# A change to a kernel

A Trainium2 kernel in Tile. Each change is traced through the code before it is run; then its result is given, and at the end why.

## The inputs

From the reference program:

~~~python
D_MODEL = 1024
BATCH = 1
SEQ = 128
DEPTH = 1
DEC_BATCH = 1
DEC_SEQ = 1024
PAST_LEN = 128
GRID_W = 64
N_HEADS = 8
N_KV_HEADS = 2
HEAD_DIM = 128
GROUP = N_HEADS // N_KV_HEADS
ATTN_WIDTH = N_HEADS * HEAD_DIM
KV_WIDTH = N_KV_HEADS * HEAD_DIM
POOL_WINDOWS = (2, 4, 8, 16)
N_POOL_GROUPS = 4
POOL_GROUP_DIM = 128
POOL_WIDTH = N_POOL_GROUPS * POOL_GROUP_DIM
IN_WIDTH = ATTN_WIDTH + 2 * KV_WIDTH + POOL_WIDTH + 2 * D_MODEL
SPLITS = (ATTN_WIDTH, ATTN_WIDTH + KV_WIDTH, ATTN_WIDTH + 2 * KV_WIDTH,
          ATTN_WIDTH + 2 * KV_WIDTH + POOL_WIDTH, ATTN_WIDTH + 2 * KV_WIDTH + POOL_WIDTH + D_MODEL)
D_FF = 2816
N_MOD = 9
ROPE_THETA = 10000.0
Q_BLOCK = 128
LN_EPS = 1e-6
RMS_EPS = 1e-6
ALPHA = (2.0 * DEPTH) ** 0.25
BETA = (8.0 * DEPTH) ** -0.25
kernel_name = "hybrid_flow_prefix_gqa_pool_macaron"
_drawn_inputs = setup_inputs
def setup_inputs(seed: int = 0) -> dict:
    key = jax.random.key(seed)
    ks = jax.random.split(key, 24)
    f32 = jnp.float32
    def nrm(k, shape, scale):
        return jax.random.normal(k, shape, f32) * scale
    return {
        'x_prompt': nrm(ks[0], (BATCH, SEQ, D_MODEL), 1.0),
        'x_sample': nrm(ks[1], (DEC_BATCH, DEC_SEQ, D_MODEL), 1.0),
        'cache_k': nrm(ks[2], (DEC_BATCH, DEPTH, PAST_LEN, N_KV_HEADS, HEAD_DIM), 1.0),
        'cache_v': nrm(ks[3], (DEC_BATCH, DEPTH, PAST_LEN, N_KV_HEADS, HEAD_DIM), 1.0),
        'c': nrm(ks[4], (DEC_BATCH, D_MODEL), 1.0),
        'c_ctx': nrm(ks[5], (D_MODEL,), 1.0),
        'w_mod': nrm(ks[6], (DEPTH, D_MODEL, N_MOD * D_MODEL), 0.1 * D_MODEL ** -0.5),
        'b_mod': nrm(ks[7], (DEPTH, N_MOD * D_MODEL), 0.01),
        'ln_g': 1.0 + nrm(ks[8], (DEPTH, 3, D_MODEL), 0.02),
        'ln_b': nrm(ks[9], (DEPTH, 3, D_MODEL), 0.02),
        'ffn1_w1': nrm(ks[10], (DEPTH, D_MODEL, 2 * D_FF), D_MODEL ** -0.5),
        'ffn1_w2': nrm(ks[11], (DEPTH, D_FF, D_MODEL), BETA * D_FF ** -0.5),
        'w_in': nrm(ks[12], (DEPTH, D_MODEL, IN_WIDTH), D_MODEL ** -0.5),
        'q_norm_g': 1.0 + nrm(ks[13], (DEPTH, HEAD_DIM), 0.02),
        'k_norm_g': 1.0 + nrm(ks[14], (DEPTH, HEAD_DIM), 0.02),
        'pool_w': nrm(ks[15], (DEPTH, N_POOL_GROUPS, POOL_GROUP_DIM, POOL_GROUP_DIM), POOL_GROUP_DIM ** -0.5),
        'pool_scale': 1.0 + nrm(ks[16], (DEPTH, POOL_WIDTH), 0.1),
        'w_up_attn': nrm(ks[17], (DEPTH, ATTN_WIDTH, D_MODEL), ATTN_WIDTH ** -0.5),
        'w_up_pool': nrm(ks[18], (DEPTH, POOL_WIDTH, D_MODEL), POOL_WIDTH ** -0.5),
        'w_out': nrm(ks[19], (DEPTH, D_MODEL, D_MODEL), BETA * D_MODEL ** -0.5),
        'ffn2_w1': nrm(ks[20], (DEPTH, D_MODEL, 2 * D_FF), D_MODEL ** -0.5),
        'ffn2_w2': nrm(ks[21], (DEPTH, D_FF, D_MODEL), BETA * D_FF ** -0.5),
    }
def setup_inputs(seed=0):
    import zlib
    import numpy as np
    out = dict(_drawn_inputs(seed))
    spreads = {}
    factors = {'cache_k': 8.0,
     'cache_v': 8.0,
     'c': 3.271,
     'b_mod': 3.966,
     'ffn1_w1': 5.971,
     'ffn1_w2': 5.94,
     'q_norm_g': 8.0,
     'k_norm_g': 8.213,
     'pool_w': 3.765,
     'pool_scale': 8.0,
     'w_up_attn': 8.0,
     'w_up_pool': 3.737,
     'w_out': 3.679,
     'ffn2_w1': 5.874,
     'ffn2_w2': 5.878}
    for name, (base, spread) in spreads.items():
        noise = np.random.default_rng([zlib.crc32(name.encode()), seed]).standard_normal(out[name].shape)
        drawn = base * np.exp(spread * noise) if base else spread * noise
        out[name] = __import__('jax').numpy.asarray(drawn.astype(out[name].dtype))
    for name, factor in factors.items():
        out[name] = (out[name] * factor).astype(out[name].dtype)
    return out
~~~

## The kernel

This version passes the check below. Parts that the changes do not touch are left out, as marked.

~~~python
from collections import deque
from contextlib import ExitStack
from functools import partial
import concourse.bass as bass
import concourse.tile as tile
from concourse import mybir
from concourse._compat import with_exitstack
from concourse.masks import make_identity
F32 = mybir.dt.float32
F32R = mybir.dt.float32r
BF16 = mybir.dt.bfloat16
AF = mybir.ActivationFunctionType
ALU = mybir.AluOpType
AX = mybir.AxisListType
P = 128
D = 1024
KC = 8
NF = 22
G = 3
GT = 384
NT = 1152
HD = 128
ALPHA = 2.0 ** 0.25
EPS = 1e-6
SCALE = float(HD) ** -0.5
WINDOWS = (2, 4, 8, 16)
CTX0 = 8
LAT0 = 8 + 128 + 16
PW = LAT0 + 1024 + 8
LAT, CTX = 0, 1
LAG = 3
DVE_KC = (1, 4, 6)
LATE = 3
ORDER = "SSSTVTVTV"
class Layer:
    def __init__(self, tc, a, ctx):
        self.tc, self.nc, self.a = tc, tc.nc, a
        self.side = deque()
        self.n = self.n_op = 0
        ep = ctx.enter_context
        self.const = ep(tc.tile_pool(name="const", bufs=1))
        self.ph = self.xs = self.hs = None
        self.feed = ep(tc.tile_pool(name="feed", bufs=1))
        self.mods = iter(())
        self.ps = ep(tc.tile_pool(name="ps", bufs=8, space=bass.MemoryType.PSUM))
        self.dram = ep(tc.tile_pool(name="dram", bufs=1, space=bass.MemoryType.DRAM))
    def name(self, s):
        self.n += 1
        return f"{s}_{self.n}"
    def add_side(self, gen):
        self.side.append(gen)
    def tick(self, n=1):
        for _ in range(n):
            while self.side:
                try:
                    next(self.side[0])
                    break
                except StopIteration:
                    self.side.popleft()
    def flush(self):
        while self.side:
            self.tick()
    def bank(self):
        return self.ps.tile([P, 512], F32, tag="w", name=self.name("w"))
    def xslot(self, shape=(P, 2, GT)):
        return self.xs.tile(list(shape), F32R, tag="x", name=self.name("x"), bufs=12)
    def qslot(self):
        return self.hs.tile([P, 2, GT], F32, tag="q", name=self.name("q"), bufs=12)
    def kvslot(self, dt=F32R, shape=(P, 2, GT)):
        return self.hs.tile(list(shape), dt, tag="kv", name=self.name("kv"), bufs=12)
    def t(self, shape, tag, dt=F32, bufs=2, pool=None):
        return (pool or self.ph).tile(list(shape), dt, tag=tag, name=self.name(tag), bufs=bufs)
    def split(self, hi, lo, src):
        self.nc.scalar.activation(hi, src, AF.Copy)
        self.nc.vector.tensor_tensor(lo, src, hi.bitcast(F32), ALU.subtract)
    def load(self, out, src):
        self.last_load = self.nc.sync.dma_start(out, src).ins
    def raw_tile(self):
        return self.feed.tile([P, D], F32, tag="raw", name=self.name("raw"), bufs=5)
    def raw(self, src, n=D):
        r = self.raw_tile()[:, :n]
        self.load(r if len(src.shape) == 2 else r.rearrange("p (a b) -> p a b", a=src.shape[1]), src)
        return r
    def weight(self, src, n=D):
        r = self.raw(src, n)
        hi, lo = self.opnd()[:, :n], self.opnd()[:, :n]
        self.split(hi, lo, r)
        return hi, lo
    def mm3(self, out, lhs, rhs, start, stop):
        (lh, ll), (rh, rl) = lhs, rhs
        mm = partial(self.nc.tensor.matmul, skip_group_check=True)
        mm(out, lhsT=lh, rhs=rh, start=start, stop=False)
        mm(out, lhsT=lh, rhs=rl, start=False, stop=False)
        mm(out, lhsT=ll, rhs=rh, start=False, stop=stop)
    def transpose(self, out, src):
        self.nc.tensor.transpose(out, src, self.ident)
    def rows(self, t):
        return slice(t * P, (t + 1) * P)
    def setup(self):
        nc, a, c = self.nc, self.a, self.const
        self.sil_t = c.tile([P, 2, KC], F32, tag="silt", name="silt")
        nc.sync.dma_start(self.sil_t, a["c_t"])
        self.ones = c.tile([1, P], F32, tag="gr", name="ones", bufs=1)
        nc.vector.memset(self.ones, 1.0)
        self.sil = [c.tile([P, D], F32, tag=f"sil{cond}", name=f"sil{cond}") for cond in range(2)]
        nc.scalar.activation(self.sil_t, self.sil_t, AF.Silu)
        self.bmod = c.tile([P, 72], F32, tag="bmod", name="bmod")
        nc.gpsimd.dma_start(self.bmod, a["b_mod"])
        self.ident = c.tile([P, P], F32, tag="ident", name="ident")
        make_identity(nc, self.ident)
        self.mhalf = c.tile([P, 16], F32, tag="mhalf", name="mhalf")
        nc.gpsimd.memset(self.mhalf, -0.5)
        self.mod = c.tile([P, 2, 72], F32, tag="mod", name="mod")
        self.modulators = [c.tile([P, 2, 2, KC], F32, tag=f"md{i}", name=f"md{i}") for i in range(3)]
        dd = lambda s, n: self.dram.tile(list(s), F32, tag=n, name=n)
# ... lines 116 to 121 left out
    def spread(self, cond, rows):
        for h, row in enumerate(rows):
            b = self.bank()
            self.nc.tensor.matmul(b, lhsT=self.ones, rhs=row[:1], start=True, stop=True)
            self.nc.scalar.activation(self.sil[cond][:, h * 512 : (h + 1) * 512], b, AF.Silu)
    def head_chunk(self, src):
        tag = "b2" if self.chunks < 8 else "b1"
        self.chunks += 1
        w = self.pools[tag].tile([P, D], F32, tag=tag, name=self.name("wm"), bufs=12 if tag == "b2" else 8)
        self.load(w if len(src.shape) == 2 else w.rearrange("p (a b) -> p a b", a=src.shape[1]), src)
        return w
    def junk(self):
        if "tmp" in self.pools:
            return self.pools["tmp"].tile([P, D], BF16, tag="tmp", name=self.name("junk"), bufs=6)
        return self.t([P, D], "junk", dt=BF16, bufs=1)
    def mod_block(self, b, src):
        nc = self.nc
        w = self.raw(src)
        for cond in range(2):
            junk = self.junk()
            nc.vector.scalar_tensor_tensor(
                junk, w, 1.0, self.sil[cond], ALU.mult, ALU.mult,
                accum_out=self.mod[:, cond, b : b + 1],
            )
            yield
    def shift_scale(self, i, kind, cond, ks, m):
        b = self.bmod[:, (3 * i + kind) * KC + ks.start : (3 * i + kind) * KC + ks.stop]
        o = self.modulators[i][:, kind, cond, ks]
        if kind == 0:
            self.nc.vector.tensor_tensor(o, m, b, ALU.add)
        else:
            self.nc.vector.scalar_tensor_tensor(o, m, 1.0, b, ALU.add, ALU.add)
    def mod_head(self, kc):
        nc, a = self.nc, self.a
        if kc in DVE_KC:
# ... lines 157 to 167 left out
        acc = self.bank()
# ... lines 169 to 184 left out
    def mod_part(self, part):
# ... lines 186 to 190 left out
        for cond in range(2):
# ... lines 192 to 194 left out
            else:
                gt = c.tile([P, KC], F32, tag="gt", name=self.name("gt"), bufs=2)
# ... lines 197 to 201 left out
                gr = c.tile([KC, P], F32, tag="gr", name=self.name("gr"), bufs=1)
                nc.scalar.activation(gr, b[:KC, :P], AF.Copy)
                nc.gpsimd.dma_start(self.gate_d[i][cond], gr)
        yield
    def modulate(self, slot, src, i, kc, g, m=None):
        m = self.raw_tile()[:, :GT] if m is None else m
        if g == 0:
            self.modulated(m[:, :P], src[:, :P], i, CTX, kc)
            self.modulated(m[:, P:], src[:, P:], i, LAT, kc)
        else:
            self.modulated(m, src, i, LAT, kc)
        self.split(slot[:, 0, :], slot[:, 1, :], m)
    def x_early(self, src, i, out, wait):
        t = lambda tag, n: self.pools["xr"].tile([P, n], F32, tag=tag, name=self.name(tag), bufs=2)
        def load(q):
            r = t("xr", 768)
            self.nc.gpsimd.dma_start(r.rearrange("p (a b) -> p a b", a=3), src[0][:, :, q * 256 : (q + 1) * 256])
            return r
        r = [load(0), load(1)]
        for _ in range(wait):
# ... lines 222 to 233 left out
    def x_from_dram(self, src, i, g, out):
        for q in range(4):
            r = self.raw(src[g][:, :, q * 256 : (q + 1) * 256], 768)
            for k in range(2):
                b = self.bank()
                for t in range(3):
                    self.transpose(b[:, t * P : (t + 1) * P], r[:, t * 256 + k * P : t * 256 + (k + 1) * P])
                s = self.xslot()
                self.modulate(s, b[:, :GT], i, 2 * q + k, g)
                out.append(s)
                yield
    def norm_consts(self, i, pool):
        nc, a = self.nc, self.a
        lg = self.t([P, D], "lg", bufs=1, pool=pool)
        lb = self.t([P, D], "lb", bufs=1, pool=pool)
        with self.tc.issue_after(self.last_load):
            nc.sync.dma_start(lg, a["ln_g"][i].partition_broadcast(P))
            nc.sync.dma_start(lb, a["ln_b"][i].partition_broadcast(P))
        return lg, lb
    def norm_gates(self, i, pool):
        out = []
        for cond in range(2):
            t = self.t([P, D], f"gate{cond}", bufs=1, pool=pool)
            flat = self.gate_d[i][cond].rearrange("k p -> (k p)")
            self.nc.sync.dma_start(t, flat.partition_broadcast(P))
            out.append(t)
        return out
    def residual_norm(self, g, acc, *args):
        for j in range(3):
            yield from self.norm_tile(3 * g + j, (acc[0][j], acc[1][j]), *args)
    def norm_tile(self, t, acc, gates, aff, res_of, dst):
# ... lines 265 to 277 left out
        nc.vector.scalar_tensor_tensor(y, res, ALPHA, y, ALU.mult, ALU.add, accum_out=mu)
        nc.vector.tensor_scalar(mu, mu, -1.0 / D, None, ALU.mult)
        nc.scalar.activation(res, y, AF.Square, bias=mu, accum_out=rs)
        nc.gpsimd.tensor_scalar(rs, rs, 1.0 / D, EPS, ALU.mult, ALU.add)
# ... lines 282 to 288 left out
    def open_pools(self, stack, name, tags):
        tile_pool = lambda t: self.tc.tile_pool(name=f"{name}_{t}", bufs=1, reuse_waits="tile")
        self.pools = {t: stack.enter_context(tile_pool(t)) for t in tags}
        self.ph = None
    def opnd(self):
        self.n_op += 1
        if "op2" in self.pools and self.n_op % 4 == 0:
            return self.pools["op2"].tile([P, 1024], F32R, tag="op2", name=self.name("op"), bufs=2)
        return self.pools["op"].tile([P, 1024], F32R, tag="op", name=self.name("op"), bufs=self.op_bufs)
    def tsum(self):
        return self.pools["ts"].tile([P, 2, 512], F32, tag="ts", name=self.name("ts"), bufs=2)
    def tmp(self):
        return self.pools["tmp"].tile([P, 512], F32, tag="tmp", name=self.name("tmp"), bufs=6)
    def pc(self, dt=F32):
        bufs = 8 if "xm" in self.pools else 12
        return self.pools["pc"].tile([P, 512], dt, tag="pc", name=self.name("pc"), bufs=bufs)
    def xm(self, dt=F32):
        return self.pools["xm"].tile([P, 512], dt, tag="xm", name=self.name("xm"), bufs=4)
    def parted(self, src, tag, bufs):
        t = self.pools[tag].tile([P, 2, 512], F32R, tag=tag, name=self.name(tag), bufs=bufs)
        self.split(t[:, 0, :], t[:, 1, :], src)
        return t[:, 0, :], t[:, 1, :]
    def wide(self, src, n=1024):
        if n == 512:
            o = self.opnd()
            hi, lo = o[:, :512], o[:, 512:]
        else:
            hi, lo = self.opnd(), self.opnd()
        self.split(hi, lo, src)
        return hi, lo
    def flat(self, t):
        return t.rearrange("p a b -> p (a b)")
    def modulated(self, out, src, i, cond, kc):
        md = self.modulators[i]
        self.nc.scalar.activation(
            out, src, AF.Identity, bias=md[:, 0, cond, kc : kc + 1], scale=md[:, 1, cond, kc : kc + 1]
        )
    def piece_place(self, n, kc):
        if n == 0 and kc < 4 and "xm" in self.pools:
            return self.xm()
        if n == 0 and kc >= 4:
            if "b2" not in self.pools:
                return self.raw_tile()[:, :512]
            return self.pools["b2"].tile([P, 512], F32, tag="b2", name=self.name("xp"), bufs=12)
        return self.pc()
    def piece_input(self, n, kc):
        m = self.piece_place(n, kc)
        self.nc.sync.dma_start(m, self.a["x_l"][n, kc])
        self.modulated(m, m, 0, LAT, kc)
        return m
    def piece_dram(self, n, kc):
        r = self.raw(self.x2_d[1 + n][:, :, kc * P : (kc + 1) * P], 512)
        b = self.bank()
        for t in range(4):
            self.transpose(b[:, t * P : (t + 1) * P], r[:, t * P : (t + 1) * P])
        m = self.piece_place(n, kc)
        self.modulated(m, b, 2, LAT, kc)
        return m
    def first_operand(self, piece, kc):
        m = piece(0, kc)
        self.first.append(m)
        self.A["A11" if kc < 4 else "A12"].append(self.parted(m, "ax", 8))
    def open_early(self, right):
        right.close()
        tile_pool = lambda t: self.tc.tile_pool(name=f"up2_{t}", bufs=1, side="right", reuse_waits="tile")
        for t in ("ax", "xm"):
            self.pools[t] = right.enter_context(tile_pool(t))
        self.begin_operands()
        def gen():
            for kc in range(KC):
                self.first_operand(self.piece_dram, kc)
                yield
        self.add_side(gen())
    def begin_operands(self):
        self.first = []
        self.A = {n: [] for n in ("A11", "A12", "A22", "S1", "S2", "S3", "S4")}
    def sum_operands(self, piece, k):
        tt = self.nc.vector.tensor_tensor
        s, r = piece(1, k), piece(1, k + 4)
        tt(s, s, r, ALU.add)
        self.A["S1"].append(self.parted(s, "b1", 8))
        return s, r
    def next_operand(self, k, s, r):
        self.nc.vector.tensor_tensor(s, s, self.first[k], ALU.subtract)
        self.A["S2"].append(self.parted(s, "b1", 8))
    def last_operands(self, k, s, r):
        tt = self.nc.vector.tensor_tensor
        x = self.first[k + 4]
        tt(x, x, s, ALU.subtract)
        self.A["S4"].append(self.parted(x, "b2", 12))
        tt(s, r, s, ALU.subtract)
        self.A["S3"].append(self.parted(s, "b2", 12))
        self.A["A22"].append(self.parted(r, "b2", 12))
    def ctx_x(self, x, i, kcs):
        for kc in kcs:
            m = self.pc()[:, :P]
            self.modulated(m, x[kc], i, CTX, kc)
            ks = slice(kc % 4 * P, (kc % 4 + 1) * P)
            self.split(self.xc[kc // 4][0][:, ks], self.xc[kc // 4][1][:, ks], m)
    def ctx_up(self, b, w, kc, n):
        hi, lo = self.wide(self.raw(w, 2 * n), 2 * n)
        ks = slice(kc % 4 * P, (kc % 4 + 1) * P)
        xh, xl = self.xc[kc // 4]
        for s in range(2):
            ns = slice(s * n, (s + 1) * n)
            self.mm3(b[s][:, :n], (xh[:, ks], xl[:, ks]), (hi[:, ns], lo[:, ns]), kc == 0, kc == KC - 1)
            yield
    def ctx_ffn(self, i, x, w1c, w1t, w2):
        nc = self.nc
        place = self.xm if "xm" in self.pools else self.pc
        self.xc = [(place(F32R), place(F32R)) for _ in range(2)]
        x()
        yield
        acc = None
        for c in range(6):
            n = 256 if c == 5 else 512
            banks = [self.bank(), self.bank()]
            for kc in range(KC):
                yield from self.ctx_up(banks, w1t[kc] if c == 5 else w1c[c, kc], kc, n)
            h = self.pc()
            nc.scalar.activation(h[:, :n], banks[0][:, :n], AF.Silu)
            nc.vector.tensor_tensor(h[:, :n], h[:, :n], banks[1][:, :n], ALU.mult)
            yield
            if acc is None:
                acc = [self.bank(), self.bank()]
            b = self.bank()
            for j in range(n // P):
                self.transpose(b[:, j * P : (j + 1) * P], h[:, j * P : (j + 1) * P])
            hh, hl = self.pc(F32R), self.pc(F32R)
            self.split(hh[:, :n], hl[:, :n], b[:, :n])
            yield
            for j in range(n // P):
                f = 4 * c + j
                js = slice(j * P, (j + 1) * P)
                hi, lo = self.wide(self.raw(w2[f]))
                for d in range(2):
                    ds = slice(d * 512, (d + 1) * 512)
                    self.mm3(acc[d], (hh[:, js], hl[:, js]), (hi[:, ds], lo[:, ds]), f == 0, f == NF - 1)
                    yield
        for d in range(2):
            o = self.pc()
            nc.scalar.activation(o, acc[d], AF.Copy)
            nc.gpsimd.dma_start(self.fc_d[i][:, d * 512 : (d + 1) * 512], o)
            yield
    def up_unit(self, b, name, w, k, start, stop):
        ks = slice(k * P, (k + 1) * P)
        self.mm3(b, (w[0][:, ks], w[1][:, ks]), self.A[name][k], start, stop)
    def up_prod(self, b, name, w, start, ticks=1):
        for k in range(4):
            self.up_unit(b, name, w, k, start and k == 0, k == 3)
        self.tick(ticks)
        if name in ("A12", "S2", "A22"):
            next(self.mods, None)
    def keep_h(self, m, n, h, h_d):
        f, kh = m % 11, m // 11
        self.nc.gpsimd.dma_start(h_d[f // 2][:, 2 * kh + n, f % 2, :], h)
# ... lines 445 to 459 left out
    def up_pair(self, m, w1, h_d):
        nc = self.nc
        add, sub = (partial(nc.vector.tensor_tensor, op=o) for o in (ALU.add, ALU.subtract))
        halves = lambda t: (t[:, :512], t[:, 512:])
        ra, rb = self.raw(w1[2 * m]), self.raw(w1[2 * m + 1])
        (b11, b21), (b12, b22) = halves(ra), halves(rb)
        hi, lo = self.wide(ra)
        Y = self.bank()
        self.up_prod(Y, "A11", (hi[:, :512], lo[:, :512]), True)
        s1 = self.tmp()
        nc.scalar.activation(s1, Y, AF.Copy)
        yield
        t = self.tsum()
        sub(t[:, 0, :], b12, b11)
        sub(t[:, 1, :], b22, t[:, 0, :])
        t12 = self.wide(self.flat(t))
        Z = self.bank()
        self.up_prod(Z, "A12", (hi[:, 512:], lo[:, 512:]), True, 2 if m < 15 else 1)
        add(s1, Z, s1)
        nc.scalar.activation(s1, s1, AF.Silu)
        yield
        w22 = self.wide(b22, 512)
        X = self.bank()
        self.up_prod(X, "S1", [halves(w)[0] for w in t12], True)
        s5 = self.tmp()
        nc.scalar.activation(s5, X, AF.Copy)
        yield
        sub(b11, t[:, 1, :], b11)
        sub(b21, b21, t[:, 1, :])
        t34 = self.wide(ra)
        self.up_prod(Y, "S2", [halves(w)[1] for w in t12], False, 2)
        u2 = self.tmp()
        nc.scalar.activation(u2, Y, AF.Copy)
        yield
        self.up_prod(X, "S4", w22, False)
        add(u2, X, u2)
        nc.vector.tensor_tensor(u2, u2, s1, ALU.mult)
        self.keep_h(m, 0, u2, h_d)
        yield
        self.up_prod(Y, "S3", [halves(w)[0] for w in t34], False)
        add(s5, Y, s5)
        yield
        self.up_prod(Y, "A22", [halves(w)[1] for w in t34], False)
        sa = self.tmp()
        nc.scalar.activation(sa, Y, AF.Silu)
        nc.vector.tensor_tensor(s5, s5, sa, ALU.mult)
        self.keep_h(m, 1, s5, h_d)
        self.h_sums(m, u2, s5, h_d)
        yield
    def lead_half(self, w1, ab, p, row):
        return w1[2 * p + ab][:, row * 512 : (row + 1) * 512]
    def lead_prod(self, b, name, w, start):
        for k in range(4):
            self.up_unit(b, name, w, k, start and k == 0, k == 3)
    def lead_first(self, w1, norm):
        W = [self.wide(self.raw(self.lead_half(w1, 0, p, 0), 512), 512) for p in range(4)]
        Y = []
        for p in range(4):
            if p == 2:
                for _ in norm:
                    pass
            Y.append(self.bank())
            self.lead_prod(Y[p], "A11", W[p], True)
        return Y
    def lead(self, w1, h_d, piece, make, Y=None):
# ... lines 525 to 527 left out
        R = range(4)
        half = partial(self.lead_half, w1)
        part = lambda ab, p, row: self.raw(half(ab, p, row), 512)
        prod = self.lead_prod
        def ready(kc):
            make(kc)
            self.first_operand(piece, kc)
        def second(p, b, whole):
            if whole:
                prod(b, "A12", W2[p], True)
            add(s1[p], b, s1[p])
            nc.scalar.activation(s1[p], s1[p], AF.Silu)
        S = []
        if Y is None:
            ready(0)
            W = [self.wide(part(0, p, 0), 512) for p in R]
            Y = [self.bank() for p in R]
            for kc in range(4):
                ready(kc + 1)
                if kc == 2:
                    W2 = [self.wide(part(0, p, 1), 512) for p in R]
                for p in R:
                    self.up_unit(Y[p], "A11", W[p], kc, kc == 0, kc == 3)
            s1 = [self.tmp() for p in R]
            for p in R:
                copy(s1[p], Y[p])
            Z = [self.bank() for p in range(2)]
            for k in range(4):
                if k < 3:
                    ready(5 + k)
                if k >= 2:
                    S += [self.sum_operands(piece, j) for j in (2 * k - 4, 2 * k - 3)]
                for p in range(2):
                    self.up_unit(Z[p], "A12", W2[p], k, k == 0, k == 3)
            for p in R:
                second(p, Z[p] if p < 2 else self.bank(), p >= 2)
        else:
            W2 = [self.wide(part(0, p, 1), 512) for p in R]
            s1 = [self.tmp() for p in R]
            for p in R:
                copy(s1[p], Y[p])
            for p in R:
                second(p, self.bank(), True)
            self.first[4:] = [piece(0, 4 + k) for k in R]
            S = [self.sum_operands(piece, k) for k in R]
        ts = [self.tsum() for _ in range(2)]
        T = [ts[p // 2][:, p % 2, :] for p in R]
        X, s5 = [], []
        for p in R:
            r = self.raw_tile()
            for ab in range(2):
                self.load(r[:, ab * 512 : (ab + 1) * 512], half(ab, p, 0))
            sub(T[p], r[:, 512:], r[:, :512])
            X.append(self.bank())
            prod(X[p], "S1", self.wide(T[p], 512), True)
            self.next_operand(p, *S[p])
        for p in R:
            r = part(1, p, 1)
            sub(T[p], r, T[p])
            prod(Y[p], "S2", self.wide(T[p], 512), False)
            self.last_operands(p, *S[p])
        for p in R:
            s5.append(self.pc())
            copy(s5[p], X[p])
            u2 = self.tmp()
            copy(u2, Y[p])
            prod(X[p], "S4", self.wide(part(1, p, 1), 512), False)
            add(u2, X[p], u2)
            nc.vector.tensor_tensor(u2, u2, s1[p], ALU.mult)
            self.keep_h(p, 0, u2, h_d)
        for p in R:
            r = part(0, p, 0)
            sub(r, T[p], r)
            prod(Y[p], "S3", self.wide(r, 512), False)
            add(s5[p], Y[p], s5[p])
            r = part(0, p, 1)
            sub(r, r, T[p])
            prod(Y[p], "A22", self.wide(r, 512), False)
            sa = self.tmp()
            nc.scalar.activation(sa, Y[p], AF.Silu)
            nc.vector.tensor_tensor(s5[p], s5[p], sa, ALU.mult)
            self.keep_h(p, 1, s5[p], h_d)
    def up(self, w1, h_d):
        cur = self.up_pair(4, w1, h_d)
        next(cur), next(cur)
        for m in range(4, NF):
            nxt = self.up_pair(m + 1, w1, h_d) if m + 1 < NF else iter(())
            for _ in range(3):
                next(cur)
            next(nxt, None)
            next(cur)
            next(nxt, None)
            next(cur)
            cur = nxt
    def down(self, i, w2, h_d, norms, order, half, last):
# ... lines 623 to 625 left out
        ops = lambda: self.pools["so"].tile([P, 1024], F32R, tag="so", name=self.name("so"), bufs=12 if last else 6)
        where = {"M1": 0, "M2": 2, "M4": 3, "M6": 4, "M5": 5, "M3": 6, "M7": 7}
        chain = [None] * len(groups)
        def left(name, g):
            c = groups[g][1]
            r = self.pools["sr"].tile([P, 1024], F32, tag="sr", name=self.name("sr"), bufs=4 if last else 3)[:, : c * 512]
            self.load(r.rearrange("p (a b) -> p a b", a=c), h_d[g][:, where[name], :c, :])
            hi, lo = ops()[:, : c * 512], ops()[:, : c * 512]
            self.split(hi, lo, r)
            return hi, lo
        def weights(f, c, kh, cols):
            r = self.raw_tile()
            for j in range(c):
                self.load(r[:, j * 512 : (j + 1) * 512], w2[11 * kh + f + j][:, cols * 512 : (cols + 1) * 512])
            return r[:, : c * 512]
        def right(name, g):
# ... lines 642 to 644 left out
            if name == "M5":
                t = self.t([P, 1024], "tc", bufs=6, pool=self.pools["tc"])[:, :n]
                sub(t, weights(f, c, 0, 1), r)
                chain[g] = r = t
# ... lines 649 to 658 left out
            return hi, lo
        def unit(acc, S, T, c, j, first, end):
            js = lambda k: slice(k * 512 + j * P, k * 512 + (j + 1) * P)
            for k in range(c):
                ks = slice(k * 512, (k + 1) * 512)
                self.mm3(acc[j], (S[0][:, js(k)], S[1][:, js(k)]), (T[0][:, ks], T[1][:, ks]), first and k == 0, end and k == c - 1)
        def product(name, acc, start, done, tail=2, ticks=1):
            kept = []
            for g, (f, c) in enumerate(groups):
                S, T = left(name, g), right(name, g)
# ... lines 669 to 681 left out
        Y = [self.bank() for _ in range(4)]
        X = [self.bank() for _ in range(4)]
# ... lines 684 to 690 left out
        def done2(j):
            copy(y2[j][:, 0, :], Y[j])
            self.add_side(norm(half[1] + j, y2[j]))
        product("M4", Y, False, done2)
        product("M3", X, False, lambda j: add(y1[j][:, 1, :], X[j], y1[j][:, 1, :]), ticks=3)
        Z = [self.bank() for _ in range(4)]
        def done1(j):
            if last and j == 3:
                finish(Z[j])
                return
            add(y1[j][:, 0, :], Z[j], y1[j][:, 0, :])
            g = norm(half[0] + j, y1[j])
            if last:
                for _ in g:
                    pass
            else:
                self.add_side(g)
# ... lines 708 to 713 left out
    def ctx_sum(self, i):
        y = self.t([P, 2, 512], "yc", bufs=1, pool=self.pools["in"])
        with self.tc.issue_after(self.last_load):
            self.nc.sync.dma_start(self.flat(y), self.fc_d[i])
        return y
    def norms(self, i, res_of, dst):
# ... lines 720 to 726 left out
        def residual(t):
            if not last_stage(i):
                res = self.t([P, D], "res", bufs=2, pool=self.pools["in"])
                nc.gpsimd.dma_start(res, res_of(t))
                return res
            res = self.t([P, D], "tc", bufs=6, pool=self.pools["tc"])
            with self.tc.issue_after(self.last_load):
                nc.sync.dma_start(res, res_of(t))
            return res
        def small(n):
            return self.t([P, 1], n, pool=self.pools.get("sm"))
# ... lines 738 to 760 left out
        def norm(t, y):
# ... lines 762 to 768 left out
            nc.vector.scalar_tensor_tensor(y, res, ALPHA, y, ALU.mult, ALU.add, accum_out=mu)
            nc.vector.tensor_scalar(mu, mu, -1.0 / D, None, ALU.mult)
            nc.scalar.activation(res, y, AF.Square, bias=mu, accum_out=rs)
            nc.gpsimd.tensor_scalar(rs, rs, 1.0 / D, EPS, ALU.mult, ALU.add)
# ... lines 773 to 780 left out
    def ffn(self, i, head, res_of, dst, order, half, beside=None, begun=None):
# ... lines 782 to 784 left out
        with ExitStack() as st:
            if begun:
                keep, Y, below = begun
                st.callback(below)
                self.open_pools(st, "up" + s, ("op2", "ts", "b1", "tmp", "pc", "b2"))
                self.pools.update(keep)
            else:
                Y = None
                self.op_bufs = 8
                self.open_pools(st, "up" + s, ("tmp", "pc", "op", "ts", "b1", "ax", "b2"))
                self.begin_operands()
            piece, make, ctx_x, mods = head()
            self.lead(a["w1_" + s], h_d, piece, make, Y)
            self.mods = mods
            self.add_side(self.ctx_ffn(i // 2, ctx_x, a["w1c_" + s], a["w1t_" + s], a["w2_" + s]))
            self.up(a["w1_" + s], h_d)
            self.flush()
            for _ in self.mods:
                pass
        if beside:
            beside()
        with ExitStack() as st:
            self.open_pools(st, "down" + s, ("tc", "xr", "y", "in", "so", "op", "sr", "rest") if i == 0 else ("op", "sr", "tc", "rest", "in", "y", "so", "sm"))
            self.op_bufs = 6 if i == 0 else 12
            self.ph = self.pools["rest"]
            self.down(i // 2, a["w2_" + s], h_d, lambda: self.norms(i, res_of, dst), order, half, last_stage(i))
    def head_input(self):
        nc, a = self.nc, self.a
        def ctx_x():
            for q in range(4):
                x = self.pc()
                nc.sync.dma_start(x[:, :256], a["x_c"][q])
                self.ctx_x({q: x[:, :P], q + 4: x[:, P:256]}, 0, (q, q + 4))
        def mods():
            for part in range(2, 5):
                yield from self.mod_part(part)
        self.chunks = 0
        rows = [self.pc() for _ in range(4)]
        for h, row in enumerate(rows):
            nc.sync.dma_start(row[:1], a["c_rows"][h // 2][:, h % 2 * 512 : (h % 2 + 1) * 512])
        def make(kc):
            if kc == 0:
                self.spread(0, rows[:2])
            self.mod_head(kc)
            if kc == 0:
                self.spread(1, rows[2:])
        return self.piece_input, make, ctx_x, mods()
    def head_dram(self):
        def ctx_x():
            r = self.raw(self.x2_d[0])
            for k in range(0, KC, 4):
                b = self.bank()
                for j in range(4):
                    self.transpose(b[:, j * P : (j + 1) * P], r[:, (k + j) * P : (k + j + 1) * P])
                self.ctx_x({k + j: b[:, j * P : (j + 1) * P] for j in range(4)}, 2, range(k, k + 4))
        return self.piece_dram, lambda kc: None, ctx_x, self.mod_part(8)
    def x2_of(self, t):
        return self.x2_d[0] if t == 0 else self.x2_d[1 + (t - 1) // 4][:, (t - 1) % 4]
    def down_unit(self, acc, w, lhs, j, first, last):
        js = slice(j * P, (j + 1) * P)
        for part, wi, f, l in ((0, 0, first, False), (0, 1, False, False), (1, 0, False, last)):
            for h in range(2):
                self.nc.tensor.matmul(
                    acc[h][j], lhsT=lhs[:, part, js], rhs=w[wi][:, h * 512 : (h + 1) * 512], start=f, stop=l
                )
    def group_down(self, units, lhs):
        acc = [[self.bank() for _ in range(3)] for _ in range(2)]
        n = units.shape[0]
        for kc in range(n):
            w = self.weight(units[kc])
            self.tick()
            for j in range(3):
                self.down_unit(acc, w, lhs[kc], j, kc == 0, kc == n - 1)
        return acc
    def mixer_in(self, first, pool):
# ... lines 860 to 862 left out
        self.kc_T = pool.tile([P, 2, P], F32, tag="kcT", name="kcT")
        self.vc = [pool.tile([P, 256], F32R, tag=f"vc{i}", name=f"vc{i}") for i in range(2)]
        with tc.tile_pool(name="pq", bufs=2, reuse_waits="tile") as pq:
            self.ph = pq
            qg = pq.tile([P, 2, HD], F32, tag="qg", name="qg", bufs=1)
# ... lines 868 to 873 left out
            ck = pq.tile([P, 2, P], F32, tag="kvs", name="ck")
            nc.sync.dma_start(ck, a["cache_k"])
            self.split(self.kT[0][0][:, :, :P], self.kT[0][1][:, :, :P], ck)
            cv = pq.tile([P, 256], F32, tag="kvs", name="cv")
# ... lines 878 to 887 left out
    def rope_table(self, t, w, qg, pq):
        nc = self.nc
        cs = self.t([P, 2, 64], "cs", pool=pq)
        nc.scalar.dma_start(cs, self.a["rope"][:, t])
        tb = self.t([P, 4, 64], "tb", pool=pq)
        for k, (trig, half) in enumerate(((0, 0), (1, 1), (1, 0), (0, 1))):
            nc.gpsimd.tensor_tensor(tb[:, k, :], cs[:, trig, :], qg[:, w, half * 64 : half * 64 + 64], ALU.mult)
        return tb
    def rms_scale(self, ss, n, scale):
        nc = self.nc
        r = self.t([P, 8], "rr")
        nc.gpsimd.tensor_scalar(r[:, :n], ss, 1.0 / HD, EPS, ALU.mult, ALU.add)
        nc.gpsimd.tensor_tensor(r[:, :n], r[:, :n], self.mhalf[:, :n], ALU.pow)
        if scale != 1.0:
            nc.gpsimd.tensor_scalar(r[:, :n], r[:, :n], scale, None, ALU.mult)
        return r[:, :n]
    def rope(self, x, o, tb, nh, pq):
        nc = self.nc
        bc = lambda k: tb[:, k, :].unsqueeze(1).broadcast_to([P, nh, 64])
        x1, x2 = x[:, :, :64], x[:, :, 64:]
        for dst, y1, y2, k, op in ((o[:, :, :64], x1, x2, 0, ALU.subtract), (o[:, :, 64:], x1, x2, 2, ALU.add)):
            tt = self.t([P, 8, 64], "rt", pool=pq, bufs=1)[:, :nh, :]
            nc.vector.tensor_tensor(dst, y1, bc(k), ALU.mult)
            nc.vector.tensor_tensor(tt, y2, bc(k + 1), ALU.mult)
            nc.vector.tensor_tensor(dst, dst, tt, op)
    def staggered(self, chain, turn):
        out = [chain(0)]
        yield
        out.append(chain(1))
        yield
        yield from turn(0, out[0])
        out.append(chain(2))
        yield
        yield from turn(1, out[1])
        yield from turn(2, out[2])
# ... lines 923 to 943 left out
        def turn(j, kr):
            b = self.bank()
            for h in range(2):
                self.transpose(b[:, h * P : (h + 1) * P], kr[:, h, :])
            src = b[:, :256].rearrange("p (h t) -> p h t", h=2)
            if g == 0 and j == 0:
                nc.scalar.activation(self.kc_T, src, AF.Copy)
            else:
                js = slice(j * P, (j + 1) * P)
                self.split(self.kT[g][0][:, :, js], self.kT[g][1][:, :, js], src)
            yield
        yield from self.staggered(chain, turn)
    def queries(self, g, acc, qg, pq):
# ... lines 957 to 972 left out
        def turn(j, qr):
            for h in range(2):
                b = self.bank()
                for k in range(4):
                    self.transpose(b[:, k * P : (k + 1) * P], qr[:, 4 * h + k, :])
                for s in range(2):
                    nc.scalar.activation(
                        self.q[g][2 * h + s][:, :, j * P : (j + 1) * P],
                        b[:, 256 * s : 256 * s + 256].rearrange("p (h t) -> p h t", h=2), AF.Copy,
                    )
                yield
        yield from self.staggered(chain, turn)
    def feature_block(self, w, xT, paced=True):
        wh, wl = self.weight(w)
        acc = self.bank()
        for kc in range(KC):
            if kc == 2:
                self.tick()
            if kc == 5 and paced:
                next(self.mods, None)
            ks = slice(kc * P, (kc + 1) * P)
            x = xT[kc]
            self.mm3(acc[:, :GT], (wh[:, ks], wl[:, ks]), (x[:, 0, :], x[:, 1, :]), kc == 0, kc == KC - 1)
        return acc
    def project(self, g, xT, qg, pq, nxt):
        nc, a = self.nc, self.a
        def pin(i):
            acc = self.feature_block(a["w_pin"][i], xT, g > 0)
            dst = self.pin[i]
            if g == 0:
                nc.scalar.activation(dst[:, CTX0 : CTX0 + P], acc[:, :P], AF.Copy)
                nc.scalar.activation(dst[:, LAT0 : LAT0 + 256], acc[:, P:GT], AF.Copy)
            else:
                o = LAT0 + g * GT - P
                nc.scalar.activation(dst[:, o : o + GT], acc[:, :GT], AF.Copy)
        for i in range(4 if g + 1 < G else 4 - LATE):
            pin(i)
        def keyvals():
            kv = [self.bank() for _ in range(3)]
            for u in range(4):
                wh, wl = self.weight(a["w_kv"][u])
                self.tick()
                for k2 in range(2):
                    kc = 2 * u + k2
                    ws = slice(k2 * 512, (k2 + 1) * 512)
                    for j in range(3):
                        js = slice(j * P, (j + 1) * P)
                        self.mm3(kv[j], (xT[kc][:, 0, js], xT[kc][:, 1, js]), (wh[:, ws], wl[:, ws]), kc == 0, kc == KC - 1)
            self.add_side(self.keys(g, kv, qg, pq))
        def gate(d):
            sg = self.t([P, 2, GT], "sg")
            for s in range(2):
                acc = self.feature_block(a["w_gate"][2 * d + s], xT, g > 0 or d > 0)
                nc.scalar.activation(sg[:, s, :], acc[:, :GT], AF.Sigmoid)
            nc.gpsimd.dma_start(self.sg_d[g][d], sg.rearrange("p a b -> p (a b)"))
        if g + 1 < G:
            for d in range(KC):
                gate(d)
                if d == 3:
                    keyvals()
            self.side.appendleft(self.x_from_dram(self.x1_d, 1, g + 1, nxt))
            acc = self.group_down(a["w_q"], xT)
            while len(nxt) < KC:
                self.tick()
            self.add_side(self.queries(g, acc, qg, pq))
        else:
            gate(0)
            gate(1)
            keyvals()
            acc = self.group_down(a["w_q"], xT)
            self.add_side(self.queries(g, acc, qg, pq))
            for d in range(2, KC):
                gate(d)
            def late():
                for i in range(4 - LATE, 4):
                    pin(i)
                    yield
            self.late = late()
    def pooling(self, pool):
        nc, a = self.nc, self.a
        pwh, pwl = self.weight(a["pool_w"], 4 * P)
        psc = pool.tile([P, 4], F32, tag="psc", name="psc")
        nc.sync.dma_start(psc, a["pool_scale"])
        edge = pool.tile([P, 4, 16], F32, tag="edge", name="edge")
# ... lines 1057 to 1137 left out
    def scores(self, t, hp, s, qh, ql):
# ... lines 1139 to 1141 left out
        S = []
# ... lines 1143 to 1161 left out
    def probs(self, s, pr, pT):
        for c in range(G):
            b = self.bank()
            for j in range(3):
                self.transpose(b[:, j * P : (j + 1) * P], pr[:, c, j * P : (j + 1) * P])
            ph, pl = pT[c]
            self.split(ph[:, :, s, :], pl[:, :, s, :], b[:, :GT].rearrange("p (j t) -> p j t", j=3))
            yield
# ... lines 1170 to 1187 left out
    def attention(self, pool):
# ... lines 1189 to 1192 left out
        def start(k):
            if k >= len(pairs):
                return
            t, hp = pairs[k]
            g, j = divmod(t, 3)
            qh = self.t([P, 2, P], "qh", dt=F32R, pool=self.mix)
            ql = self.t([P, 2, P], "ql", dt=F32R, pool=self.mix)
            self.split(qh, ql, self.q[g][hp][:, :, j * P : (j + 1) * P])
            st[k] = [qh, ql, None]
# ... lines 1202 to 1205 left out
        V = nothing
        for n in range(n2 + LAG + 2):
# ... lines 1208 to 1210 left out
            S = T = nothing
            if n < n2:
                S = self.scores(*pairs[k], s, st[k][0], st[k][1])
            m = n - LAG
            if 0 <= m < n2:
# ... lines 1216 to 1218 left out
                T = self.probs(sm, pr.pop(m), st[km][2])
            m = n - LAG - 2
            if m >= 0 and m % 2 == 0:
                V = self.values(*pairs[m // 2], st.pop(m // 2)[2])
# ... lines 1223 to 1239 left out
        for kc in range(KC):
# ... lines 1241 to 1262 left out
    def run(self):
# ... lines 1264 to 1267 left out
        def beside():
            self.xs = right.enter_context(tc.tile_pool(name="xs", bufs=1, side="right", reuse_waits="tile"))
# ... lines 1270 to 1276 left out
        Y = self.mixer(x, right)
        def below(*_):
            right.close()
            mix.close()
        self.ffn(2, self.head_dram, self.x2_of, lambda t: a["y"][self.rows(t)], None, (1, 5), begun=(self.pools, Y, below))
    def mixer(self, x, right):
        tc, a = self.tc, self.a
        with tc.tile_pool(name="pin", bufs=1, reuse_waits="tile") as pool, tc.tile_pool(
            name="hs", bufs=1, reuse_waits="tile"
        ) as self.hs:
            self.pin = [pool.tile([P, PW], F32, tag=f"pin{i}", name=f"pin{i}") for i in range(4)]
            self.q = [[self.qslot() for _ in range(4)] for _ in range(G)]
            with tc.tile_pool(name="mix", bufs=1, reuse_waits="tile") as mix:
                self.mix = mix
                def mods():
                    for part in (5, 6):
                        yield from self.mod_part(part)
                self.mods = mods()
                self.mixer_in(x, mix)
                with tc.tile_pool(name="at", bufs=1, reuse_waits="tile") as ap:
                    self.ph = ap
                    self.attention(ap)
            with tc.tile_pool(name="uo", bufs=1, reuse_waits="tile") as ap:
# ... lines 1300 to 1315 left out
def last_stage(i):
    return i == 2
@with_exitstack
def layer_kernel(ctx: ExitStack, tc: tile.TileContext, a):
    Layer(tc, a, ctx).run()
_OUTS = {"y": (NT, D), "new_k": (P, 256), "new_v": (P, 256)}
# ... lines 1322 to 1325 left out
    def cols(w, nb):
        k = w.shape[0] // P
        return con(w.reshape(k, P, nb, P).transpose(2, 1, 0, 3)).reshape(nb, P, k * P)
    def paired(w):
        b = cols(w, w.shape[1] // P)
        n = b.shape[0] // 2
        return con(b.reshape(2, n, P, -1).transpose(1, 0, 2, 3)).reshape(2 * n, P, -1)
    def chunks(w, at, n, width):
        b = w.reshape(KC, P, 2, -1)[..., at : at + n * width].reshape(KC, P, 2, n, width)
        return con(b.transpose(3, 0, 1, 2, 4)).reshape(n, KC, P, 2 * width)
# ... lines 1336 to 1392 left out
def kernel(**inputs):
# ... lines 1394 to 1397 left out
    a = {k: nc.dram_tensor(k, v.shape, F32, kind="ExternalInput").ap() for k, v in arrays.items()}
    for k, shape in _OUTS.items():
        a[k] = nc.dram_tensor(k, shape, F32, kind="ExternalOutput").ap()
# ... lines 1401 to 1411 left out
~~~

## The check

Each version is built for the chip and then run in the instruction-level simulator with its race detector on. The run must end, and the outputs must be finite and agree with the reference within bounds. A version can fail by a data race, a semaphore race, a deadlock, NaN or inf, wrong values, a read of memory that it has not written, or a refusal by the build. The simulator fills memory that was never written with NaN and refuses most reads of bytes that still belong to an earlier tile. Tile gives a tile its slot at its first write; tiles of one tag take their slots in the order in which the code first writes them, while other ready work may be reordered; a deadlock over slots is found when the kernel is built.

## Change 1, to the kernel above

~~~diff
--- before.py
+++ after.py
@@ -304,8 +304,10 @@
         return self.pools["pc"].tile([P, 512], dt, tag="pc", name=self.name("pc"), bufs=bufs)
     def xm(self, dt=F32):
         return self.pools["xm"].tile([P, 512], dt, tag="xm", name=self.name("xm"), bufs=4)
-    def parted(self, src, tag, bufs):
-        t = self.pools[tag].tile([P, 2, 512], F32R, tag=tag, name=self.name(tag), bufs=bufs)
+    def part_place(self, tag, bufs):
+        return self.pools[tag].tile([P, 2, 512], F32R, tag=tag, name=self.name(tag), bufs=bufs)
+    def parted(self, src, tag, bufs, t=None):
+        t = self.part_place(tag, bufs) if t is None else t
         self.split(t[:, 0, :], t[:, 1, :], src)
         return t[:, 0, :], t[:, 1, :]
     def wide(self, src, n=1024):
@@ -324,11 +326,9 @@
             out, src, AF.Identity, bias=md[:, 0, cond, kc : kc + 1], scale=md[:, 1, cond, kc : kc + 1]
         )
     def piece_place(self, n, kc):
-        if n == 0 and kc < 4 and "xm" in self.pools:
-            return self.xm()
-        if n == 0 and kc >= 4:
-            if "b2" not in self.pools:
-                return self.raw_tile()[:, :512]
+        if n == 0 and "b2" not in self.pools:
+            return self.raw_tile()[:, :512]
+        if n == 0 and (kc >= 4 or "xm" in self.pools):
             return self.pools["b2"].tile([P, 512], F32, tag="b2", name=self.name("xp"), bufs=12)
         return self.pc()
     def piece_input(self, n, kc):
@@ -375,9 +375,10 @@
         tt = self.nc.vector.tensor_tensor
         x = self.first[k + 4]
         tt(x, x, s, ALU.subtract)
+        early = self.part_place("b2", 12) if "xm" in self.pools else None
         self.A["S4"].append(self.parted(x, "b2", 12))
         tt(s, r, s, ALU.subtract)
-        self.A["S3"].append(self.parted(s, "b2", 12))
+        self.A["S3"].append(self.parted(s, "b2", 12, early))
         self.A["A22"].append(self.parted(r, "b2", 12))
     def ctx_x(self, x, i, kcs):
         for kc in kcs:
@@ -405,7 +406,7 @@
             banks = [self.bank(), self.bank()]
             for kc in range(KC):
                 yield from self.ctx_up(banks, w1t[kc] if c == 5 else w1c[c, kc], kc, n)
-            h = self.pc()
+            h = self.tmp() if c == 0 and "xm" in self.pools else self.pc()
             nc.scalar.activation(h[:, :n], banks[0][:, :n], AF.Silu)
             nc.vector.tensor_tensor(h[:, :n], h[:, :n], banks[1][:, :n], ALU.mult)
             yield
@@ -538,7 +539,8 @@
             add(s1[p], b, s1[p])
             nc.scalar.activation(s1[p], s1[p], AF.Silu)
         S = []
-        if Y is None:
+        begun = Y is not None
+        if not begun:
             ready(0)
             W = [self.wide(part(0, p, 0), 512) for p in R]
             Y = [self.bank() for p in R]
@@ -568,19 +570,36 @@
                 copy(s1[p], Y[p])
             for p in R:
                 second(p, self.bank(), True)
-            self.first[4:] = [piece(0, 4 + k) for k in R]
-            S = [self.sum_operands(piece, k) for k in R]
+            self.tick(18)
         ts = [self.tsum() for _ in range(2)]
         T = [ts[p // 2][:, p % 2, :] for p in R]
         X, s5 = [], []
-        for p in R:
+        def first_sum(p):
             r = self.raw_tile()
             for ab in range(2):
                 self.load(r[:, ab * 512 : (ab + 1) * 512], half(ab, p, 0))
             sub(T[p], r[:, 512:], r[:, :512])
-            X.append(self.bank())
-            prod(X[p], "S1", self.wide(T[p], 512), True)
-            self.next_operand(p, *S[p])
+            return self.wide(T[p], 512)
+        if begun:
+            W = [first_sum(p) for p in R]
+            self.first = [piece(0, k) for k in R]
+            X = [self.bank() for _ in range(2)]
+            for k in R:
+                S.append(self.sum_operands(piece, k))
+                for p in range(2):
+                    self.up_unit(X[p], "S1", W[p], k, k == 0, k == 3)
+            for p in (2, 3):
+                X.append(self.bank())
+                prod(X[p], "S1", W[p], True)
+                if p == 2:
+                    self.first += [piece(0, 4 + k) for k in R]
+            for k in R:
+                self.next_operand(k, *S[k])
+        else:
+            for p in R:
+                X.append(self.bank())
+                prod(X[p], "S1", first_sum(p), True)
+                self.next_operand(p, *S[p])
         for p in R:
             r = part(1, p, 1)
             sub(T[p], r, T[p])
@@ -607,6 +626,8 @@
             nc.scalar.activation(sa, Y[p], AF.Silu)
             nc.vector.tensor_tensor(s5[p], s5[p], sa, ALU.mult)
             self.keep_h(p, 1, s5[p], h_d)
+            if begun:
+                self.tick(3)
     def up(self, w1, h_d):
         cur = self.up_pair(4, w1, h_d)
         next(cur), next(cur)
@@ -794,9 +815,13 @@
                 self.open_pools(st, "up" + s, ("tmp", "pc", "op", "ts", "b1", "ax", "b2"))
                 self.begin_operands()
             piece, make, ctx_x, mods = head()
+            context = self.ctx_ffn(i // 2, ctx_x, a["w1c_" + s], a["w1t_" + s], a["w2_" + s])
+            if begun:
+                self.add_side(context)
             self.lead(a["w1_" + s], h_d, piece, make, Y)
             self.mods = mods
-            self.add_side(self.ctx_ffn(i // 2, ctx_x, a["w1c_" + s], a["w1t_" + s], a["w2_" + s]))
+            if not begun:
+                self.add_side(context)
             self.up(a["w1_" + s], h_d)
             self.flush()
             for _ in self.mods:
@@ -997,7 +1022,7 @@
     def project(self, g, xT, qg, pq, nxt):
         nc, a = self.nc, self.a
         def pin(i):
-            acc = self.feature_block(a["w_pin"][i], xT, g > 0)
+            acc = self.feature_block(a["w_pin"][i], xT, False)
             dst = self.pin[i]
             if g == 0:
                 nc.scalar.activation(dst[:, CTX0 : CTX0 + P], acc[:, :P], AF.Copy)
@@ -1022,7 +1047,7 @@
         def gate(d):
             sg = self.t([P, 2, GT], "sg")
             for s in range(2):
-                acc = self.feature_block(a["w_gate"][2 * d + s], xT, g > 0 or d > 0)
+                acc = self.feature_block(a["w_gate"][2 * d + s], xT, d > (3 if g + 1 == G else 0))
                 nc.scalar.activation(sg[:, s, :], acc[:, :GT], AF.Sigmoid)
             nc.gpsimd.dma_start(self.sg_d[g][d], sg.rearrange("p a b -> p (a b)"))
         if g + 1 < G:
~~~

### Trace

1. Hunks in order.
- `part_place` split out of `parted`; optional `t`. Tags b1, b2, ax.
- `piece_place`: without a b2 pool every n == 0 piece goes to raw; with xm and b2, all eight go to b2; otherwise unchanged.
- `last_operands`: tile object `early` (b2), later used for S3.
- `ctx_ffn`: first `h` in tmp when xm exists.
- `lead`: `begun` flag, `self.tick(18)`, `first_sum`, re-read of all eight n == 0 pieces, interleaved S1 products, `tick(3)` per trip of the last loop.
- `ffn`: `context` made early and, if begun, queued before `lead`.
- `project`: pins no longer advance `mods`; gates do so for fewer d.

2. First ffn. There xm is absent and b2 present, so kc < 4 gives `self.pc()` and kc >= 4 gives b2, as before. `begun` is False: the else branch runs bank, S1 product, `next_operand`, with `first_sum` evaluated just after the bank() call. The bank's first write is the matmul, so nothing moves. `context` is an unstarted generator, queued after `lead` as before.

3. `open_early`: do raw pieces overfill five slots? Each `first_operand` makes `r` (raw), a bank, then `m` (raw); `m` is read by `parted` and stays in `self.first`. Does anything read it later? The begun path reassigns `self.first = [piece(0, k) for k in R]` before `next_operand`, and `sum_operands` does not read it. So each `m` ends at its split, with two raw tiles made per kc. Whether b2 is absent from the pools at that moment lies in left-out mixer lines; either branch returns a place written by `modulated` before it is read.

4. How far does `tick(18)` take the context? Tick 1 makes the four xm tiles of `xc`, runs `x()`, yields. Ticks 2 to 17 are 8 kc times 2 yields. Tick 18 writes `h`, multiplies by `banks[1]`, yields. So it stops with both banks' last reads traced. This needs nothing ahead in `side`. The `open_early` generator must be exhausted in effect, since `A12` is indexed to 3 by `second` before the tick, and a finished generator costs no tick in the `while`. Unfinished norms that write x2_d would have been read too early by the `piece(1, ...)` of the earlier `lead`. The mixer's flush itself is left out.

5. Who writes what `x()` reads? `self.raw(self.x2_d[0])` reads norm rows t = 0, and `modulated(..., 2, CTX, ...)` reads `modulators[2]`. The LAT half of those was needed in `open_early`, and `mod_part` loops `for cond in range(2)`. The x2_d writer is in left-out lines; the DRAM tile carries the dependence.

6. PSUM banks, eight in tag w. Y holds 4 throughout. In `second`, one transient. In tick 1, transients; then the two context banks: 6. They end at tick 18. Pieces 0..3: one transient each. X[0], X[1]: 6, and the pieces of `sum_operands` turn over in the other 2. X[2]: 7, and `self.first += [piece(0, 4 + k) ...]` uses the eighth, one after another. X[3] is then the eighth, after those transients have been read by ScalarE. No bank is requested until the last loop, where X is dead after the S4 add, so `acc` (2) and `b` (1) fit with Y: 7. Ticks in that loop total 12: 1 for split, 8 for j and d, then 3 units of c = 1 with two new banks, by which time p = 3 has finished with Y. No starvation.

7. pc, 8 slots. `ctx_x` uses eight short-lived tiles before the sums. The four (s, r) pairs then take all 8 until `last_operands`. Would any pc tile be needed in between? `h` would have been, but it is in tmp; the next are `s5[p]`, after `last_operands`. In the last loop s5 holds 4 and hh, hl add 2: 6.

8. tmp, 6 slots. Four s1, `h`, and u2[0] make 6. u2[1] waits for s1[0] or u2[0], both released by the p = 0 multiply and store, which do not depend on u2[1]. sa[0] comes when all s1 are dead; `h` is transposed in the tick after sa[0]. Closed without a cycle.

9. b2, 12 slots. Eight xp tiles; first[0..3] die in `next_operand`, leaving 4 held. Trip k = 0 adds S4, S3, A22 and frees first[4]: 6 held. k = 1: 8. k = 2: 10, with first[7] included. k = 3: S4 makes 11, first[7] then frees, S3 and A22 make 12. Does `early` change this? Its tile() call precedes S4's, but Tile gives the slot at first write, which is in `parted(s, ..., early)` after S4's split. Order S4, S3, A22 stays.

10. b1: S1 four, then S2 four, of 8. ts: two tiles, four halves T, held to the last loop as before. `W` holds four one-tile operands; W2 is dead by then, and `lead` held four such operands in W2 already. xm: the four xc tiles are now the only printed users, so the context no longer waits for pieces.

11. Values. `up_unit(X[p], "S1", W[p], k, k == 0, k == 3)` uses `A["S1"][k]` just appended; X[0] and X[1] interleave in separate banks. The Trainium skill's PSUM page says a start clears bits over its own bank's region, so separate banks do not disturb one another. S1's split precedes the in-place `s - first[k]`; S4 then takes x - s, S3 takes r - s, as before. All eight pieces are rebuilt from x2_d[1], so `first[k]` holds the same numbers.

12. `mods` in the mixer. Per part, eight blocks at two yields plus the printed last yield suggest 17, so 34 for parts 5 and 6; the loop in `mod_part` is left out. Calls now: g = 0, d 1..7, 14; g = 1, 14; g = 2, d 4..7, 8; total 36. That covers 34, all inside `project`. How part 7 arrives is in unseen lines and cannot be judged. After `lead`, `self.mods = mods` is set before `up`; `lead_prod` never steps mods, and `tick` does not either.

13. Operand legality: `h` in tmp is F32 [P, 512], written by ScalarE, multiplied by VectorE with one PSUM input, then transposed; the same types as in pc. GpSimd gains no PSUM operand.

14. Weighing: no fault found. The riskiest accesses are the b2 slots with eight resident pieces and the context banks across the begun lead; step 9's count of 12 and the stop of `tick(18)` after the `h` multiply close them. The remaining doubt is the left-out mixer lines and the number of mods steps. A pass is the forecast.

Verdict before the run: it passes the check (chance of passing: 82 in 100).

### Result

The version passed the check.

## Why change 1 passed

A near version deadlocked:

~~~text
DeadlockException: Deadlock detected!
Tile raw_3368_17465 (needed by I-17466, InstDMACopy from kernel.py::77) is waiting for a slot of tag 'raw' of pool 'feed' (bufs=5); all of that tag's slots are held by raw_3351_17388, raw_3354_17397, raw_3358_17422, raw_3361_17431, raw_3365_17456.
Tile w_3352_17390 (needed by I-17391, InstMatmult from kernel.py::96) is waiting for a slot of tag 'w' of pool 'ps' (bufs=8); all of that tag's slots are held by w_3256_16965, w_3257_16978, w_3270_17036, w_3271_17049, w_3340_17350, w_3341_17351, w_3342_17352, w_3343_17353.
If the tiles on a line above must be live at the same time, raise bufs= for their tag or give some of them another tag.
[cut]
~~~

From that version to this one:

~~~diff
--- before.py
+++ after.py
@@ -583,10 +583,15 @@
         if begun:
             W = [first_sum(p) for p in R]
-            X = [self.bank() for p in R]
+            self.first = [piece(0, k) for k in R]
+            X = [self.bank() for _ in range(2)]
             for k in R:
                 S.append(self.sum_operands(piece, k))
-                for p in R:
+                for p in range(2):
                     self.up_unit(X[p], "S1", W[p], k, k == 0, k == 3)
-            self.first = [piece(0, k) for k in range(KC)]
+            for p in (2, 3):
+                X.append(self.bank())
+                prod(X[p], "S1", W[p], True)
+                if p == 2:
+                    self.first += [piece(0, 4 + k) for k in R]
             for k in R:
                 self.next_operand(k, *S[k])
@@ -1043,5 +1048,5 @@
             sg = self.t([P, 2, GT], "sg")
             for s in range(2):
-                acc = self.feature_block(a["w_gate"][2 * d + s], xT, g > 0 or d > 0)
+                acc = self.feature_block(a["w_gate"][2 * d + s], xT, d > (3 if g + 1 == G else 0))
                 nc.scalar.activation(sg[:, s, :], acc[:, :GT], AF.Sigmoid)
             nc.gpsimd.dma_start(self.sg_d[g][d], sg.rearrange("p a b -> p (a b)"))
~~~

The tightest place is the begun lead. The four `Y` banks stay live, since the later products still accumulate into them, and every `piece_dram` call needs one more bank for its transposes. Tag `w` has `bufs=8`. By the language's rule, a bank takes its slot at its first write.

The near version made all four `X` banks and, inside the k loop, ran `for p in R:` after each `sum_operands`. At k = 0 the two pieces still found free banks. The four first `S1` products then took the rest, to be held past k = 3, until the `S4` sums are read. At k = 1 the piece had no bank, yet those sums need that piece. The message fits: `w_3352_17390` waits, held off by `w_3340` to `w_3343` (likely `X`) and four older banks (likely `Y`). Its neighbour `raw_3351_17388` is likely that piece's load. Five unread pieces then fill `raw`, so `raw_3368_17465` waits as a consequence.

The passing lines build pieces 0 to 3 first and interleave `for p in range(2):`, so Y 4 plus X 2 leaves two banks for pieces. X[2] makes seven. `if p == 2: self.first += ...` runs the last four pieces through the eighth bank before X[3] takes it.

On a chip. No chip run of this version is shown, and a pass in the simulator leaves that open.

The trace in hindsight. The forecast was right. Step 6 decided it: Y 4, X[0] and X[1] 6, X[2] 7, late pieces through the eighth, then X[3]. The near version's message confirms that budget from the other side, with eight banks held and a ninth wanted.

Step 14 ranks the b2 slots and the context banks first, although the X banks against the pieces were where the near version failed; step 6 had counted them.

Steps 3, 4, 5 and 12 leaned on left-out lines: the pools at `open_early`, the mixer's flush, the x2_d writer, and the length of `mod_part`. The pass settles for the simulator that none of these breaks the kernel. It does not confirm the count of 34.

To carry over. When accumulating products are interleaved with making their own operands through the same PSUM tag, count the accumulators open from the first partial product and check that a bank remains for each operand still to be made.
